# A change to a kernel

A Trainium2 kernel in Tile. Each change is traced through the code before it is run; then its result is given, and at the end why.

## The inputs

From the reference program:

~~~python
D_MODEL = 1024
BATCH = 1
SEQ = 2048
DEPTH = 1
MEM_LEN = 256
HEAD_DIM = 64
CHUNK = 128
A_GROUPS = 4
A_WIDTH = D_MODEL // 2
A_GROUP_W = A_WIDTH // A_GROUPS
SWA_HEADS = 4
SWA_KV_HEADS = 2
SWA_WIDTH = SWA_HEADS * HEAD_DIM
SWA_KV_WIDTH = SWA_KV_HEADS * HEAD_DIM
WINDOW = 128
MEM_HEADS = 4
MEM_WIDTH = MEM_HEADS * HEAD_DIM
MIX_WIDTH = A_WIDTH + SWA_WIDTH + MEM_WIDTH
IN_WIDTH = 2 * A_WIDTH + SWA_WIDTH + 2 * SWA_KV_WIDTH + MEM_WIDTH + MIX_WIDTH
N_BUCKETS = 32
MAX_DISTANCE = 128
EPS = 1e-6
NEG = -1e30
kernel_name = "hymba_gmlp_swa_sink_memxattn_layer"
_drawn_inputs = setup_inputs
def setup_inputs(seed: int = 0) -> dict:
    key = jax.random.key(seed)
    ks = jax.random.split(key, 16)
    f32 = jnp.float32
    x = jax.random.normal(ks[0], (BATCH, SEQ, D_MODEL), f32)
    mem = jax.random.normal(ks[1], (BATCH, MEM_LEN, D_MODEL), f32)
    pre_norm_g = 1.0 + 0.05 * jax.random.normal(ks[2], (DEPTH, D_MODEL), f32)
    post_norm_g = 1.0 + 0.05 * jax.random.normal(ks[3], (DEPTH, D_MODEL), f32)
    mem_norm_g = 1.0 + 0.05 * jax.random.normal(ks[4], (DEPTH, D_MODEL), f32)
    w_in = jax.random.normal(ks[5], (DEPTH, D_MODEL, IN_WIDTH), f32) * D_MODEL ** -0.5
    w_mem_kv = jax.random.normal(ks[6], (DEPTH, D_MODEL, 2 * MEM_WIDTH), f32) * D_MODEL ** -0.5
    v_norm_g = 1.0 + 0.05 * jax.random.normal(ks[7], (DEPTH, A_WIDTH), f32)
    v_norm_b = 0.02 * jax.random.normal(ks[8], (DEPTH, A_WIDTH), f32)
    w_spatial = jax.random.normal(ks[9], (DEPTH, A_GROUPS, CHUNK, CHUNK), f32) * CHUNK ** -0.5
    b_spatial = 1.0 + 0.1 * jax.random.normal(ks[10], (DEPTH, A_GROUPS, CHUNK), f32)
    attn_sinks = 0.5 * jax.random.normal(ks[11], (DEPTH, SWA_HEADS), f32)
    rel_bias = 0.5 * jax.random.normal(ks[12], (N_BUCKETS, SWA_HEADS), f32)
    w_out = jax.random.normal(ks[13], (DEPTH, MIX_WIDTH, D_MODEL), f32) * MIX_WIDTH ** -0.5
    return {"x": x, "mem": mem, "pre_norm_g": pre_norm_g, "post_norm_g": post_norm_g,
            "mem_norm_g": mem_norm_g, "w_in": w_in, "w_mem_kv": w_mem_kv,
            "v_norm_g": v_norm_g, "v_norm_b": v_norm_b, "w_spatial": w_spatial,
            "b_spatial": b_spatial, "attn_sinks": attn_sinks, "rel_bias": rel_bias,
            "w_out": w_out}
def setup_inputs(seed=0):
    import zlib
    import numpy as np
    out = dict(_drawn_inputs(seed))
    spreads = {}
    factors = {'mem_norm_g': 8.0,
     'v_norm_g': 16.544,
     'v_norm_b': 42.891,
     'attn_sinks': 64.0,
     'b_spatial': 5.411,
     'rel_bias': 8.0}
    for name, (base, spread) in spreads.items():
        noise = np.random.default_rng([zlib.crc32(name.encode()), seed]).standard_normal(out[name].shape)
        drawn = base * np.exp(spread * noise) if base else spread * noise
        out[name] = __import__('jax').numpy.asarray(drawn.astype(out[name].dtype))
    for name, factor in factors.items():
        out[name] = (out[name] * factor).astype(out[name].dtype)
    return out
~~~

## The kernel

This version passes the check below. Parts that the changes do not touch are left out, as marked.

~~~python
import math
from contextlib import ExitStack, contextmanager
import concourse.bass as bass
import concourse.tile as tile
from concourse import mybir
from concourse.masks import make_identity
from concourse._compat import with_exitstack
F32 = mybir.dt.float32
F32R = mybir.dt.float32r
AF = mybir.ActivationFunctionType
ALU = mybir.AluOpType
AX = mybir.AxisListType
P = 128
D = 1024
KC = D // P
SEQ = 2048
TS = 512
NT = SEQ // TS
MEM = 256
EPS = 1e-6
NEG = -1e30
GELU_A = 0.044715
GELU_C = math.sqrt(2.0 / math.pi)
SCRATCH = 1024
SCALE = 64 ** -0.5
U_V, U_SV, U_K, U_Q, U_MQ, U_Z, U_U, U_O, U_MK, U_MV = 0, 4, 5, 6, 8, 10, 18, 22, 30, 32
N_UNITS = 34
W_OPS = ("B11", "B21", "B22", "T1", "T2", "T3", "T4")
STORE_AFTER = 6
TURN_SLOT = 30
A_SLOTS0, A_SLOTS = (14, 5, 8, 13, 35, 8, 11), (7, 5, 8, 13, 27, 7, 11)
@with_exitstack
def kernel_body(
    ctx: ExitStack,
# ... lines 35 to 48 left out
):
    nc = tc.nc
    PSUM = bass.MemoryType.PSUM
    hp = ctx.enter_context(tc.tile_pool(name="hp", bufs=1))
    wp = ctx.enter_context(tc.tile_pool(name="wp", bufs=4))
    phase = ctx.enter_context(ExitStack())
    cp = phase.enter_context(tc.tile_pool(name="cp", bufs=1))
    sp = phase.enter_context(tc.tile_pool(name="sp", bufs=2))
    tiny = phase.enter_context(tc.tile_pool(name="tiny", bufs=2))
    ps_mm = ctx.enter_context(tc.tile_pool(name="ps_mm", bufs=4, space=PSUM))
    ps_t = ctx.enter_context(tc.tile_pool(name="ps_t", bufs=4, space=PSUM))
    dram = ctx.enter_context(tc.tile_pool(name="dram", bufs=1, space=bass.MemoryType.DRAM))
    ctx.enter_context(tc.manual_schedule(engines={mybir.EngineType.PE, mybir.EngineType.SP}))
    def f32(ap):
        return ap.bitcast(F32)
    def split(hi, lo, src, lo_engine=None):
        nc.scalar.copy(hi, src)
        (lo_engine or nc.vector).tensor_tensor(lo, src, f32(hi), ALU.subtract)
    order = []
    for t in range(NT):
        order += [(U_V + j, t) for j in range(4)] + [(U_SV, t), (U_K, t), (U_Q, t), (U_Q + 1, t)]
        order += [(U_MQ, t), (U_MQ + 1, t), (U_Z + 4, t), (U_Z + 5, t)]
        if t == 0:
            order += [(U_MK, t), (U_MK + 1, t), (U_MV, t), (U_MV + 1, t)]
        order += [(U_U, t), (U_Z, t), (U_U + 1, t), (U_Z + 1, t), (U_Z + 6, t), (U_Z + 7, t),
                  (U_U + 2, t), (U_Z + 2, t), (U_U + 3, t), (U_Z + 3, t)]
    order += [("T2", 0), ("T2", 1), ("T3", 0), ("T3", 1)]
    ready = {}
    split_d = dram.tile([U_O, P, 2, D], F32, name="split_d")
    stored_at = {u: 1 if u < U_SV else NT if u < U_MQ else 0 for u in range(U_O)}
    wo_d = {op: dram.tile([2, P, 2, D], F32, name=f"wo_{op}") for op in W_OPS}
    yd = dram.tile([NT, KC, P, TS], F32, name="yd")
    sums_d = {n: dram.tile([4, P, TS], F32, name=f"sd_{n}") for n in ("S1", "S4")}
    made, stores = set(), []
    def raw_tile(name, shape=(P, D)):
        return wp.tile(list(shape), F32, tag="wraw", name=name, bufs=3)
    def load_unit(i):
        u, t = order[i]
        if u in wo_d or t > stored_at.get(u, 0):
            return
        raws[i] = raw_tile(f"wraw_{t}_{u}")
        for c in (slice(0, 512), slice(512, D)) if i == 0 else (slice(0, D),):
            nc.sync.dma_start(raws[i][:, c], wst[u][:, c])
            yield
    def split_unit(i):
        u, t = order[i]
        w = wp.tile([P, 2, D], F32R, tag="whl", name=f"whl_{t}_{u}")
        ready[u, t] = w
        if i not in raws:
            nc.sync.dma_start(f32(w), wo_d[u][t] if u in wo_d else split_d[u])
            return
        raw = raws.pop(i)
        for c in (slice(0, 512), slice(512, D)) if i == 0 else (slice(0, D),):
            split(w[:, 0, c], w[:, 1, c], raw[:, c], nc.vector if (i % 3 == 2 and i > 14) or i == 0 else nc.gpsimd)
        if stored_at.get(u) == t:
            stores.append((i, u, w))
    raws, loaded, halved = {}, [0], [0]
    def weight_unit(u, t):
        i = order.index((u, t))
        while halved[0] < min(i + 4, len(order)):
            if loaded[0] == halved[0]:
                list(load_unit(loaded[0]))
                loaded[0] += 1
            split_unit(halved[0])
            halved[0] += 1
        while loaded[0] < min(i + 5, len(order)):
            list(load_unit(loaded[0]))
            loaded[0] += 1
        while stores and stores[0][0] <= i:
            _, v, w = stores.pop(0)
            nc.sync.dma_start(split_d[v], f32(w))
        return ready.pop((u, t))
    def rms_rstd(ss, n, eps, name, tag=""):
        c = ss.shape[-1]
        a = tiny.tile([P, c], F32, tag=f"rs_a{c}", name=f"rsa_{name}")
        nc.vector.tensor_scalar(a, ss, 1.0 / n, eps, ALU.mult, ALU.add)
        r = tiny.tile([P, c], F32, tag=f"rs_r{c}{tag}", name=f"rsr_{name}")
        nc.gpsimd.tensor_tensor(r, a, mhalf[:, :c], ALU.pow)
        return r
    hTs = [hp.tile([P, 2, KC, TS], F32R, name=f"hT{i}") for i in range(2)]
    ident = cp.tile([P, P], F32, name="ident")
    make_identity(nc, ident)
    turn = cp.tile([P, P], F32, name="turn")
    nc.gpsimd.memset(turn, 0.0)
    nc.gpsimd.affine_select(turn, turn, [[1, P]], ALU.not_equal, 1.0, base=1 - P, channel_multiplier=1)
    mhalf = tiny.tile([P, 4], F32, tag="mhalf", name="mhalf", bufs=1)
    nc.vector.memset(mhalf, -0.5)
    colt = tiny.tile([P, 24], F32, tag="colt", name="colt", bufs=1)
    nc.scalar.dma_start(colt, cols)
    rel_t = tiny.tile([33, 4], F32, tag="rel_t", name="rel_t", bufs=1)
    hot_t = sp.tile([33, 383], F32, tag="xk", name="hot_t", bufs=2)
    nc.scalar.dma_start(rel_t, rel)
    nc.scalar.dma_start(hot_t, hot)
    warm = ps_t.tile([P, P], F32, tag="t", name="warm")
    for _ in range(8):
        nc.tensor.matmul(warm, ident, ident, start=True, stop=True)
    g_pre, g_mem = colt[:, 0:8], colt[:, 8:16]
    def token_stats(t):
        ss = tiny.tile([P, 4], F32, tag="ss", name=f"ss_{t}")
        for i in range(4):
            if t > 0:
                xs = raw_tile(f"xs_{t}_{i}")
            elif i % 2 == 0:
                xp = sp.tile([P, 2, D], F32, tag="vhat", name=f"xp_{i}", bufs=1)
            if t == 0:
                xs = xp[:, i % 2, :]
            r0 = t * TS + i * P
            nc.sync.dma_start(xs, x[r0 : r0 + P, :])
            nc.scalar.activation(xs, xs, AF.Square, accum_out=ss[:, i : i + 1])
            if i < 3:
                yield
        yield rms_rstd(ss, D, EPS, f"x{t}", "x")
    def along(rstd, t):
        bc = ps_t.tile([P, TS], F32, tag="t", name=f"bc_{t}")
        for i in range(4):
            nc.tensor.matmul(bc[:, i * P : (i + 1) * P], rstd[:, i : i + 1].broadcast_to([P, P]),
                             ident, start=True, stop=True)
        bcs = sp.tile([P, TS], F32, tag="bcs", name=f"bcs_{t}", bufs=2)
        nc.vector.tensor_copy(bcs, bc)
        return bcs
    def split_h(xk, t, k, bcs):
        hT = hTs[t % 2]
        g = g_pre[:, k : k + 1]
        if bcs is None:
            nc.scalar.mul(hT[:, 0, k, :], xk, g)
            nc.vector.scalar_tensor_tensor(hT[:, 1, k, :], xk, g, f32(hT[:, 0, k, :]), ALU.mult, ALU.subtract)
        else:
            nc.vector.scalar_tensor_tensor(xk, xk, g, bcs, ALU.mult, ALU.mult)
            split(hT[:, 0, k, :], hT[:, 1, k, :], xk)
    def load_h(t, k, bcs):
        xk = sp.tile([P, TS], F32, tag="xk", name=f"xk_{t}_{k}", bufs=2)
        nc.sync.dma_start(xk, xT[t, k])
        split_h(xk, t, k, bcs)
    late = {}
    def group(w, t, tag, pool=None, slot=None, scaled=True):
        ps = (pool or ps_mm).tile([P, TS], F32, tag="t" if pool else "mm", name=f"g_{tag}")
        n = 0
        hT = hTs[t % 2]
        for k in range(KC):
            for wi, hi in ((0, 0), (0, 1), (1, 0)):
                nc.tensor.matmul(ps, w[:, wi, k * P : (k + 1) * P], hT[:, hi, k, :],
                                 start=(n == 0), stop=(n == 3 * KC - 1))
                n += 1
            if slot and k % 2 and k < KC - 1:
                slot(k // 2)
        if t == 0 and scaled:
            sc = sp.tile([P, TS], F32, tag="a", name=f"sc_{tag}", bufs=3)
            nc.vector.tensor_tensor(sc, ps, late["bcs"], ALU.mult)
            ps = sc
        return ps
    wsp = cp.tile([P, 4, P], F32, name="wsp")
    bsp_t = sp.tile([P, 512], F32, tag="xk", name="bsp_t", bufs=2)
    sink_bc = tiny.tile([P, 4], F32, tag="sink_bc", name="sink_bc", bufs=1)
    ones = cp.tile([P, P], F32, name="ones")
    addend = cp.tile([P, 4, P], F32, name="addend")
    g_v = tiny.tile([P, 4], F32, tag="g_v", name="g_v", bufs=1)
    bias = cp.tile([P, 4, 256], F32, name="bias")
    vec_d = dram.tile([4, 383], F32, name="vec_d")
    def load_constants():
        nc.sync.dma_start(wsp, wspT)
        nc.sync.dma_start(bsp_t, bsp.broadcast_to([P, 512]))
        nc.sync.dma_start(sink_bc, sinks.broadcast_to([P, 4]))
        nc.vector.memset(ones, 1.0)
        nc.vector.tensor_scalar(g_v, colt[:, 16:20], 0.25, None, ALU.mult)
        nc.gpsimd.affine_select(wsp, wsp, [[0, 4], [1, P]], ALU.is_ge, 0.0, base=0, channel_multiplier=-1)
    def bias_constants():
        ad = ps_t.tile([P, 4, P], F32, tag="t", name="ad")
        nc.tensor.matmul(ad, ones, wsp, start=True, stop=True)
        for g in range(4):
            nc.vector.scalar_tensor_tensor(addend[:, g, :], ad[:, g, :], colt[:, 20 + g : 21 + g],
                                           bsp_t[:, g * P : (g + 1) * P], ALU.mult, ALU.add)
        nc.vector.tensor_scalar(addend, addend, 0.25, None, ALU.mult)
    def bias_vector():
        bv = ps_t.tile([4, 383], F32, tag="t", name="bv")
        nc.tensor.matmul(bv, rel_t, hot_t, start=True, stop=True)
        bvs = sp.tile([4, 383], F32, tag="e", name="bvs", bufs=3)
        nc.scalar.copy(bvs, bv)
        nc.scalar.dma_start(vec_d, bvs)
    def bias_rows():
        src = bass.AP(tensor=vec_d.tensor, offset=vec_d.offset, ap=[[1, P], [383, 4], [1, 256]])
        late["rows"] = sp.tile([P, 4, 256], F32, tag="O", name="bias_rows", bufs=1)
        nc.sync.dma_start(late["rows"], src)
    def bias_turned():
        for i in range(2):
            hs = slice(2 * i, 2 * i + 2)
            bt = ps_t.tile([P, 2, 256], F32, tag="t", name=f"bt_{i}")
            nc.tensor.matmul(bt, turn, late["rows"][:, hs, :], start=True, stop=True)
            nc.scalar.copy(bias[:, hs, :], bt)
    MK = cp.tile([P, 4, 2, MEM], F32R, name="MK")
    MV = cp.tile([P, 2, 4, 2, 64], F32R, name="MV")
    def prep_memory():
        mts = []
        for i in range(2):
            mts.append(sp.tile([P, 4, MEM], F32, tag=f"S{2 + i}", name=f"mt_{i}", bufs=1))
            nc.sync.dma_start(mts[i], memT[:, 4 * i : 4 * i + 4, :])
        ssm = tiny.tile([P, 2], F32, tag="ssm", name="ssm", bufs=1)
# ... lines 245 to 257 left out
    def memory_along():
        bc = ps_t.tile([P, MEM], F32, tag="t", name="bc_mem")
        for i in range(2):
            nc.tensor.matmul(bc[:, i * P : (i + 1) * P], late["rstd_mem"][:, i : i + 1].broadcast_to([P, P]),
                             ident, start=True, stop=True)
        late["bcs_mem"] = sp.tile([P, MEM], F32, tag="oh", name="bcs_mem", bufs=1)
        nc.scalar.mul(late["bcs_mem"], bc, SCALE)
    def project_memory(mT, slot):
        for u in range(4):
            w = weight_unit((U_MK if u < 2 else U_MV) + u % 2, 0)
            ps = ps_mm.tile([P, MEM], F32, tag="mm", name=f"gm_{u}")
# ... lines 269 to 278 left out
            if u < 2:
                mks = sp.tile([P, MEM], F32, tag="e", name=f"mks_{u}", bufs=3)
# ... lines 281 to 286 left out
            else:
                mvs = sp.tile([P, MEM], F32, tag="e", name=f"mvs_{u}", bufs=3)
                nc.scalar.copy(mvs, ps)
                late[u] = mvs
    def turn_values(u):
        tp = ps_mm.tile([P, 2, 2, 64], F32, tag="mm", name=f"mvt_{u}")
        for i in range(2):
            nc.tensor.transpose(tp[:, i].rearrange("p a b -> p (a b)"), late[u][:, i * P : (i + 1) * P], ident)
        hs = slice(2 * (u - 2), 2 * (u - 2) + 2)
        for i in range(2):
            r, hi = late["rstd_mem"][:, i : i + 1], MV[:, i, hs, 0, :]
            nc.scalar.mul(hi, tp[:, i], r)
            nc.vector.scalar_tensor_tensor(MV[:, i, hs, 1, :], tp[:, i], r, f32(hi), ALU.mult, ALU.subtract)
    KK = cp.tile([P, 2, 2, P + TS], F32R, name="KK")
    SV = cp.tile([P, 5, 2, 2, 64], F32R, name="SV")
    def split_heads(ps, tag, shape_tag):
        S = sp.tile([P, 2, TS], F32R, tag=shape_tag, name=f"S_{tag}", bufs=1)
        for e in range(2):
            src = ps[64 * e : 64 * e + 64, :]
            nc.scalar.copy(S[0:64, e, :], src)
            nc.vector.tensor_tensor(S[64:128, e, :], src, f32(S[0:64, e, :]), ALU.subtract)
        return S
    def window_unit(t, c, S, O, done):
        tag = f"b{t}_{c}"
        first = t == 0 and c == 0
        scale = late["rstd_q"][:, c : c + 1] if t == 0 else SCALE
        Lc = sp.tile([P, 4, P + 4], F32, tag="L", name=f"Lc_{tag}", bufs=4)
        nm = tiny.tile([P, 4], F32, tag="nm4", name=f"nm_{tag}")
        den = tiny.tile([P, 4], F32, tag="den4", name=f"den_{tag}")
        nc.vector.tensor_copy(Lc[:, :, P], sink_bc)
        for kv in range(2):
            hs = slice(2 * kv, 2 * kv + 2)
            lg = ps_t.tile([P, 2, 256], F32, tag="t", name=f"l_{tag}_{kv}")
# ... lines 320 to 326 left out
            L = sp.tile([P, 2, 256], F32, tag="L", name=f"L_{tag}_{kv}", bufs=4)
# ... lines 328 to 336 left out
        tp = ps_t.tile([P, 4, P], F32, tag="t", name=f"tp_{tag}")
        for h in range(4):
            nc.tensor.transpose(tp[:, h, :], Lc[:, h, :P], ident)
        own = sp.tile([P, 2, 4, P], F32R, tag="pT", name=f"po_{tag}")
        split(own[:, 0], own[:, 1], tp)
        if not first:
            prev = sp.tile([P, 2, 4, P], F32R, tag="pT", name=f"pp_{tag}")
# ... lines 344 to 349 left out
        o = ps_t.tile([P, 2, 256], F32, tag="t", name=f"o_{tag}")
# ... lines 351 to 356 left out
        oh = sp.tile([64, 2, 256], F32, tag="oh", name=f"oh_{tag}", bufs=1)
# ... lines 358 to 362 left out
    def memory_unit(t, h, cc, S, O, done):
        tag = f"c{t}_{h}_{cc}"
        lg = ps_t.tile([P, 2, 256], F32, tag="t", name=f"l_{tag}")
# ... lines 366 to 370 left out
        p = sp.tile([P, 2, 256], F32, tag="L", name=f"L_{tag}", bufs=4)
        nm = tiny.tile([P, 2], F32, tag="nm", name=f"nm_{tag}", bufs=4)
        den = tiny.tile([P, 2], F32, tag="den", name=f"den_{tag}", bufs=4)
# ... lines 374 to 383 left out
        tp = ps_t.tile([P, 2, 256], F32, tag="t", name=f"tp_{tag}")
# ... lines 385 to 387 left out
        pT = sp.tile([P, 2, 2, 256], F32R, tag="pT", name=f"pT_{tag}")
        split(pT[:, 0], pT[:, 1], tp)
        yield
        o = ps_t.tile([P, 256], F32, tag="t", name=f"o_{tag}")
        for n, (s, j) in enumerate(((0, 0), (0, 1), (1, 0), (1, 1))):
            nc.tensor.matmul(o, MV[:, j, h].rearrange("p a b -> p (a b)"), pT[:, s, j, :], start=(n == 0), stop=(n == 3))
        oh = sp.tile([64, 256], F32, tag="oh", name=f"oh_{tag}", bufs=1)
        nc.scalar.copy(oh, o[64:128, :])
        r0 = 64 * (h % 2)
        nc.vector.tensor_tensor(O()[r0 : r0 + 64, h // 2, 2 * cc * P : 2 * (cc + 1) * P], o[0:64, :], oh, ALU.add)
        done()
    def gelu2(ps, tag, out_tag, bufs):
        e = sp.tile([P, TS], F32, tag="e", name=f"e_{tag}", bufs=3)
        nc.scalar.activation(e, ps, AF.Square, scale=math.sqrt(GELU_A))
        nc.vector.scalar_tensor_tensor(e, e, 1.0, ps, ALU.add, ALU.mult)
        nc.scalar.activation(e, e, AF.Tanh, scale=GELU_C)
        G = sp.tile([P, TS], F32, tag=out_tag, name=f"G_{tag}", bufs=bufs)
        nc.vector.scalar_tensor_tensor(G, e, 1.0, ps, ALU.add, ALU.mult)
        return G
    def silu2(ps, tag, out_tag, bufs):
        G = sp.tile([P, TS], F32, tag=out_tag, name=f"Z_{tag}", bufs=bufs)
        nc.scalar.activation(G, ps, AF.Tanh, scale=0.5)
        nc.vector.scalar_tensor_tensor(G, G, 1.0, ps, ALU.add, ALU.mult)
        return G
    tick, stores_due = [0], []
    def store_later(dst, src, slots=STORE_AFTER):
        stores_due.append((tick[0] + slots, dst, src))
    def flush_stores(everything=False):
        for s in [s for s in stores_due if everything or s[0] <= tick[0]]:
            stores_due.remove(s)
            nc.sync.dma_start(s[1], s[2])
    def minus(out, a, b):
        nc.vector.tensor_tensor(out, a, b, ALU.subtract)
    @contextmanager
    def behind():
        now = tc.cur_priority
        tc.cur_priority = now + 2000
        yield
        tc.cur_priority = now
    def weight_operands(j, place):
        r, n = {}, {}
        def load(block):
            r[block] = raw_tile(f"wo_{block}_{j}")
            nc.sync.dma_start(r[block], wst[U_O + {"11": 0, "21": 2, "12": 4, "22": 6}[block] + j])
        def operand(op, raw, half):
            i = n.setdefault(op, len(n) % 4)
            w = place[:, :, 2 * i : 2 * i + 2, :]
            with behind():
                split(w[:, 0, half], w[:, 1, half], r[raw][:, half * 512 : half * 512 + 512])
            if half:
                store_later(wo_d[op][j], f32(w).rearrange("p s k n -> p s (k n)"))
        def difference(new, a, b, at, half):
            c = slice(half * 512, half * 512 + 512)
            r[new] = r[at]
            with behind():
                minus(r[new][:, c], r[a][:, c], r[b][:, c])
        def halves(s, f, *args):
            return [(s + half, lambda half=half: f(*args, half)) for half in range(2)]
        yield 2, lambda: (load("11"), load("12"))
        yield from halves(6, operand, "B11", "11")
        yield from halves(9, difference, "T1", "12", "11", "11")
        yield 10, lambda: load("22")
        yield from halves(13, operand, "T1", "T1")
        yield from halves(16, difference, "T3", "22", "12", "12")
        yield from halves(19, operand, "B22", "22")
        yield from halves(22, operand, "T3", "T3")
        yield from halves(25, difference, "T2", "22", "T1", "22")
        yield 27, lambda: load("21")
        yield from halves(29, operand, "T2", "T2")
        yield from halves(32, operand, "B21", "21")
        yield from halves(35, difference, "T4", "21", "T2", "21")
        yield from halves(38, operand, "T4", "T4")
    def first_sums(place):
        def some(k, s):
            r = {}
            def load(block):
                r[block] = raw_tile(f"ya_{block}_{k}", (P, 2, TS))
                t, k0 = int(block[0]) - 1, 4 * (int(block[1]) - 1) + k
                nc.sync.dma_start(r[block], yd[t, k0 : k0 + 2].rearrange("k p n -> p k n"))
            def out(name, src):
                store_later(sums_d[name][k : k + 2].rearrange("k p n -> p k n"), src)
            def operand(i, block, half):
                with behind():
                    split(place[:, 0, 4 * i + k + half, :], place[:, 1, 4 * i + k + half, :], r[block][:, half])
            def combine(into, a, b, op, half):
                with behind():
                    nc.vector.tensor_tensor(r[into][:, half], r[a][:, half], r[b][:, half], op)
            def halves(s, f, *args):
                return [(s + half, lambda half=half: f(*args, half)) for half in range(2)]
            yield s, lambda: [load(b) for b in ("11", "21", "22")]
            yield from halves(s + 4, combine, "21", "11", "21", ALU.subtract)
            yield from halves(s + 6, operand, 1, "21")
            yield from halves(s + 8, combine, "22", "22", "21", ALU.subtract)
            yield from halves(s + 10, operand, 0, "22")
            yield s + 11, lambda: load("12")
            yield from halves(s + 12, combine, "11", "22", "11", ALU.add)
            yield s + 14, lambda: out("S1", r["11"])
            yield from halves(s + 16, combine, "12", "12", "22", ALU.subtract)
            yield s + 18, lambda: out("S4", r["12"])
        yield from some(0, 4)
        yield from some(2, 31)
    for t in range(NT):
        hT = hTs[t % 2]
        vps = [ps_mm.tile([P, TS], F32, tag="mm", name=f"v_{t}_{i}") for i in range(4)]
        if t == 0:
            xj = []
            for j in range(4):
                xj.append(sp.tile([P, 2, TS], F32, tag=f"S{j}", name=f"xj_{j}", bufs=1))
                for n, _ in enumerate(load_unit(j)):
                    ks = slice(n, n + 1) if j == 0 else slice(0, 2)
                    nc.sync.dma_start(xj[j][:, ks], xT[t, 2 * j : 2 * j + 2][ks].rearrange("k p n -> p k n"))
            loaded[0] = 4
            stats = token_stats(t)
            next(stats)
            next(stats)
        for j in range(4):
            if t == 0:
                for kk in range(2):
                    split_h(xj[j][:, kk, :], t, 2 * j + kk, None)
            w = weight_unit(U_V + j, t)
            if t == 0 and j in (1, 2):
                late["rstd"] = next(stats)
            passes = [(hi, wi, kk) for hi, wi in ((0, 0), (1, 0), (0, 1)) for kk in range(2)]
            if t == 0 and j == 0:
                passes.sort(key=lambda p: p[2])
            by_bank = j == 3 or (j == 0 and t > 0)
            steps = [(i, *s) for i in range(4) for s in passes] if by_bank else [(i, *s) for s in passes for i in range(4)]
            for i, hi, wi, kk in steps:
                nc.tensor.matmul(vps[i], hT[:, hi, 2 * j + kk, i * P : (i + 1) * P],
                                 w[:, wi, kk * 512 : (kk + 1) * 512],
                                 start=(j == 0 and (hi, wi, kk) == passes[0]),
                                 stop=(j == 3 and (hi, wi, kk) == passes[-1]))
            tick[0] += 4
            flush_stores()
            if t == 0 and j == 0:
                bias_vector()
            if t == 0 and j == 1:
                bias_rows()
            if t == 0 and j == 3:
                load_constants()
                prep = prep_memory()
                next(prep)
        vhat = sp.tile([P, 4, 4, P], F32, tag="vhat", name=f"vhat_{t}", bufs=1)
        for i in range(4):
            v = vps[i]
            if t == 0:
                v = sp.tile([P, TS], F32, tag="a", name=f"sc_v{i}", bufs=3)
                nc.scalar.activation(v, vps[i], AF.Copy, scale=late["rstd"][:, i : i + 1])
            G = gelu2(v, f"v{t}_{i}", "G", 2)
            st = tiny.tile([P, 4, 6], F32, tag="st", name=f"st_{t}_{i}")
            mv = tiny.tile([P, 4, 2], F32, tag="mv", name=f"mv_{t}_{i}")
            for g in range(4):
                nc.vector.bn_stats(st[:, g, :], G[:, g * P : (g + 1) * P])
            for g in range(4):
                nc.vector.bn_aggr(mv[:, g, :], st[:, g, :])
            rv = rms_rstd(mv[:, :, 1], 1, 4 * EPS, f"v{t}_{i}")
            nb = tiny.tile([P, 4], F32, tag="nb", name=f"nb_{t}_{i}")
            nc.vector.scalar_tensor_tensor(nb, mv[:, :, 0], -1.0, rv, ALU.mult, ALU.mult)
            for g in range(4):
                nc.scalar.activation(vhat[:, i, g, :], G[:, g * P : (g + 1) * P], AF.Identity,
                                     bias=nb[:, g : g + 1], scale=rv[:, g : g + 1])
        if t == 0:
            zero = sp.tile([P, 256], F32, tag="oh", name="zero", bufs=1)
# ... lines 551 to 553 left out
        else:
            nc.vector.tensor_copy(KK[:, :, :, 0:P], f32(KK[:, :, :, TS : TS + P]))
            nc.gpsimd.tensor_copy(SV[:, 0], f32(SV[:, 4]))
        def rstd_along(i):
            if t == 0 and i == 2:
                late["bcs"] = along(late["rstd"], t)
                late["rstd_q"] = tiny.tile([P, 4], F32, tag="rstd_q", name="rstd_q", bufs=1)
                nc.vector.tensor_scalar(late["rstd_q"], late["rstd"], SCALE, None, ALU.mult)
        svs = group(weight_unit(U_SV, t), t, f"sv{t}", ps_t, rstd_along)
        if t > 0:
            ps, svs = svs, sp.tile([P, TS], F32, tag="e", name=f"svs_{t}", bufs=3)
            nc.scalar.copy(svs, ps)
        ps = group(weight_unit(U_K, t), t, f"k{t}", ps_t)
        for kv in range(2):
            src = ps[64 * kv : 64 * kv + 64, :]
            split(KK[0:64, kv, 0, P:], KK[0:64, kv, 1, P:], src)
            nc.scalar.copy(KK[64:128, kv, :, P:], f32(KK[0:64, kv, :, P:]))
        def values(i):
            if i == 0:
                tp = ps_t.tile([P, 4, 2, 64], F32, tag="t", name=f"svt_{t}")
                for c in range(4):
                    nc.tensor.transpose(tp[:, c].rearrange("p a b -> p (a b)"), svs[:, c * P : (c + 1) * P], ident)
                split(SV[:, 1:5, :, 0, :], SV[:, 1:5, :, 1, :], tp)
        q0 = group(weight_unit(U_Q, t), t, f"q{t}_0", slot=values, scaled=False)
        SB, SC, O, ZB = [split_heads(q0, f"q{t}_0", "S0")], [], {}, {}
        if t == 0:
            bias_constants()
            bias_turned()
        def out_tile(name):
            if name not in O:
                O[name] = sp.tile([P, 2, TS], F32, tag="O", name=f"O{name}_{t}", bufs=1)
            return O[name]
        def finish(name, k, z):
            for i in range(2):
                nc.vector.scalar_tensor_tensor(ZB[z + i], O[name][:, i, :], 0.5, ZB[z + i], ALU.mult, ALU.mult)
                store_later(yd[t, k + i], ZB[z + i])
        def unit(n):
            if n < 4:
                return window_unit(t, n, SB, out_tile("B"), (lambda: finish("B", 4, 0)) if n == 3 else (lambda: None))
            h, cc = divmod(n - 4, 2)
            return memory_unit(t, h, cc, SC[h // 2], lambda: out_tile("C"),
                               (lambda: finish("C", 6, 2)) if n == 11 else (lambda: None))
        stages = {}
        for n in range(12):
            aw, dw, bw, cw, am, bm, cm = A_SLOTS if t else A_SLOTS0
            a, b, c = (aw + dw * n, bw, cw) if n < 4 else (am + 3 * (n - 4), bm, cm)
            for d, stage in ((0, 2), (b, 1), (c, 0)):
                stages.setdefault(a + d, []).append((stage, n))
        running = {}
        at = [0]
        n_slots = 60 if t else 68
        jobs = {}
        if t + 1 < NT:
            def stats_next():
                late["next"] = next(gen)
            def along_next():
                late["bcs_next"] = along(late["next"], t + 1)
            gen = token_stats(t + 1)
            s_stats, s_along, step = (n_slots - 25, n_slots - 15, 1.6) if t else (n_slots - 20, n_slots - 10, 1)
            for i in range(4):
                jobs.setdefault(s_stats + 2 * i, []).append(stats_next)
            jobs.setdefault(s_along, []).append(along_next)
            for k in range(KC):
                jobs.setdefault(s_along + 1 + int(step * k), []).append(lambda k=k: load_h(t + 1, k, late["bcs_next"]))
        if t:
            for s, job in first_sums(hTs[0]) if t == NT - 1 else weight_operands(t - 1, hTs[1 - t % 2]):
                jobs.setdefault(s, []).append(job)
        def slot(_=None):
            tick[0] += 1
            flush_stores()
            for job in jobs.pop(at[0], []):
                job()
            for stage, n in sorted(stages.pop(at[0], [])):
                if stage == 2:
                    running[n] = unit(n)
                next(running[n], None)
            if t == 0 and at[0] == TURN_SLOT:
                turn_values(3)
            at[0] += 1
        def slotted(u, tag, scaled=True):
            ps = group(weight_unit(u, t), t, tag, slot=slot, scaled=scaled)
            return ps
        SB.append(split_heads(slotted(U_Q + 1, f"q{t}_1", False), f"q{t}_1", "S1"))
        slot()
        for i in range(2):
            if t == 0:
                late["mT"] = next(prep)
            SC.append(split_heads(slotted(U_MQ + i, f"mq{t}_{i}", False), f"mq{t}_{i}", f"S{2 + i}"))
            slot()
        def gate_bc(i):
            ps = slotted(U_Z + 4 + i, f"z{t}_{4 + i}")
            ZB[i] = silu2(ps, f"z{t}_{4 + i}", "ZB", 2)
            slot()
        def gate_a(g):
            U = gelu2(slotted(U_U + g, f"u{t}_{g}"), f"u{t}_{g}", "G", 2)
            pg = ps_t.tile([P, 4, P], F32, tag="t", name=f"sg_{t}_{g}")
            for i in range(4):
                nc.tensor.matmul(pg[:, i, :], vhat[:, i, g, :], wsp[:, g, :], start=True, stop=True)
            a = sp.tile([P, 4, P], F32, tag="a", name=f"a_{t}_{g}", bufs=3)
# ... lines 653 to 657 left out
            Z = silu2(slotted(U_Z + g, f"z{t}_{g}"), f"z{t}_{g}", "G", 2)
# ... lines 659 to 673 left out
    def place(i, half):
        return hTs[i][:, :, 4 * half : 4 * half + 4, :]
    def load_operand(op, i, half):
        for j in range(2):
            nc.sync.dma_start(f32(hTs[i][:, :, 4 * half + 2 * j : 4 * half + 2 * j + 2, :]),
                              wo_d[op][j].rearrange("p s (k n) -> p s k n", k=2))
        return place(i, half)
# ... lines 681 to 683 left out
    B11 = load_operand("B11", 1, 0)
    flush_stores(True)
    phase.close()
    p2 = ctx.enter_context(tc.tile_pool(name="p2", bufs=1))
    tiny2 = ctx.enter_context(tc.tile_pool(name="tiny2", bufs=2))
    gpost_bc = p2.tile([P, D], F32, name="gpost_bc")
    mhalf2 = tiny2.tile([P, 4], F32, tag="mhalf2", name="mhalf2", bufs=1)
    nc.vector.memset(mhalf2, -0.5)
    def rows(w):
        return lambda s, k: w[:, s, k, :]
    def pieces(ws):
        return lambda s, k: ws[k // 2][:, s, (k % 2) * 512 : (k % 2) * 512 + 512]
    ctx.enter_context(tc.manual_schedule(engines={getattr(mybir.EngineType, e) for e in ("PE", "SP", "DVE", "Activation", "Pool")}))
    lo, hi = slice(0, 512), slice(512, D)
    yraw, yops, held = {}, {}, {}
    def load_y(n, p):
        a = p2.tile([P, 4, TS], F32, tag=f"y{PLACES[p][n]}", name=f"y{n}_{p}")
        src = sums_d[n] if n in sums_d else yd[2 * p + int(n[0]) - 1, 4 * (int(n[1]) - 1) : 4 * int(n[1])]
        nc.sync.dma_start(a, src.rearrange("k p n -> p k n"))
        yraw[n, p] = a
    PLACES = ({"11": 0, "12": 1, "S1": 2, "22": 3, "S4": 4}, {"11": 0, "22": 1, "21": 2, "12": 3, "S2": 4})
    def combine(new, a, op, b, p, half, into=None):
        ks = slice(2 * half, 2 * half + 2)
        if (new, p) not in yraw:
            yraw[new, p] = yraw[into, p] if into else p2.tile([P, 4, TS], F32, tag=f"y{PLACES[p][new]}", name=f"y{new}_{p}")
        nc.vector.tensor_tensor(yraw[new, p][:, ks], yraw[a, p][:, ks], yraw[b, p][:, ks], op)
    def rounded(name, p, half):
        if half == 0:
            yops[name, p] = p2.tile([P, 2, 4, TS], F32R, tag="yop", name=f"yop_{name}_{p}", bufs=2)
        ks = slice(2 * half, 2 * half + 2)
        nc.scalar.copy(yops[name, p][:, 0, ks], yraw[name, p][:, ks])
    def rest(name, p, half):
        ks = slice(2 * half, 2 * half + 2)
        w = yops[name, p]
        nc.vector.tensor_tensor(w[:, 1, ks], yraw[name, p][:, ks], f32(w[:, 0, ks]), ALU.subtract)
    def squares(o, c, ss, col):
        junk = p2.tile([P, 512], F32, tag="junk", name="junk")
        nc.scalar.activation(junk, o[:, c], AF.Square, accum_out=ss[:, col : col + 1])
    def times_g(o, c):
        nc.vector.tensor_tensor(o[:, c], o[:, c], gpost_bc[:, c], ALU.mult)
    n_xr = [0]
    def residual_load(t, m):
        if n_xr[0] % 4 == 3:
            xr = p2.tile([P, D], F32, tag="xr", name=f"xr_{t}_{m}")
        else:
            xr = raw_tile(f"xr_{t}_{m}")
        n_xr[0] += 1
        nc.sync.dma_start(xr, x[t * TS + m * P : t * TS + (m + 1) * P, :])
        held["xr", t, m] = xr
    def row_scale(ss, t, m):
        a = tiny2.tile([P, 1], F32, tag="a1", name=f"a1_{t}_{m}", bufs=4)
        nc.vector.tensor_scalar(a, ss[:, 0:1], 1.0 / D, EPS, ALU.mult, ALU.add)
        nc.vector.scalar_tensor_tensor(a, ss[:, 1:2], 1.0 / D, a, ALU.mult, ALU.add)
        r = tiny2.tile([P, 1], F32, tag="r1", name=f"r1_{t}_{m}", bufs=4)
        nc.gpsimd.tensor_tensor(r, a, mhalf2[:, 0:1], ALU.pow)
        held["r", t, m] = r
    def rows_end(o, t, m, c=slice(0, D)):
        xr = held["xr", t, m]
        nc.vector.scalar_tensor_tensor(o[:, c], o[:, c], held["r", t, m], xr[:, c], ALU.mult, ALU.add)
    def rows_out(o, t, m, c=slice(0, D), queue=None):
        (queue or nc.sync).dma_start(out[t * TS + m * P : t * TS + (m + 1) * P, c], o[:, c])
    work = {}
    def at(step, f, *args):
        work.setdefault(step, []).append((f, args))
    A, B = {}, {"B11": rows(B11), "T2": pieces(T2), "T3": pieces(T3)}
    def weights(op, i, half):
        B[op] = rows(load_operand(op, i, half))
    at(0, weights, "B21", 1, 1)
    for n in ("11", "12"):
        at(0, load_y, n, 0)
    at(0, lambda: nc.sync.dma_start(gpost_bc, gpost.broadcast_to([P, D])))
    at(0, load_y, "S1", 0)
    at(7, weights, "T1", 0, 0)
    at(8, load_y, "22", 0)
    at(8, weights, "T4", 0, 1)
    at(11, weights, "B22", 1, 0)
    at(12, load_y, "S4", 0)
    at(12, load_y, "11", 1)
    at(13, load_y, "22", 1)
    at(15, load_y, "21", 1)
    at(19, load_y, "12", 1)
    at(27, weights, "B11", 1, 0)
    at(39, weights, "B22", 1, 0)
    for i in range(4):
        at((4, 6, 7, 9)[i], rounded, ("11", "12")[i // 2], 0, i % 2)
# ... lines 769 to 775 left out
    for half in range(2):
        at(17 + half, combine, "S3", "11", ALU.subtract, "21", 1, half, "21")
        at(22 + half, combine, "S2", "22", ALU.subtract, "S3", 1, half)
        for name, s in (("S2", 24), ("S3", 28), ("11", 32), ("12", 36)):
            at(s + half, rounded, name, 1, half)
            at(s + half, rest, name, 1, half)
        at(34 + half, combine, "S1", "S2", ALU.add, "11", 1, half, "S3")
        at(42 + half, combine, "S4", "12", ALU.subtract, "S2", 1, half, "12")
    osa, osb, ssa, ssb = ([[None] * 4, [None] * 4] for _ in range(4))
    def end_of(rows_of, ss_of, p, t, m, s):
        at(s, lambda: rows_end(rows_of[p][m], t, m))
        at(s + 1, lambda: rows_out(rows_of[p][m], t, m))
    for m in range(4):
        for p in range(2):
            for t, s in ((2 * p + 1, 19 + m), (2 * p, (26 if p == 0 else 23) + m)):
                at(28 * p + s, residual_load, t, m)
            end_of(osb, ssb, p, 2 * p + 1, m, 28 * p + (26 if p == 0 else 22) + m)
        end_of(osa, ssa, 0, 0, m, (30, 31, 32, 33)[m])
        if m < 2:
            end_of(osa, ssa, 1, 2, m, 28 + 26 + m)
    def do_work(step, now):
        for f, args in work.pop(step, []):
            if (f is rounded) == now:
                f(*args)
            else:
                work.setdefault(step, []).append((f, args))
    def product(a, w, banks, first):
        for m in range(4):
            n = 0
            for k in range(4):
                for s, v in ((0, 0), (0, 1), (1, 0)):
                    nc.tensor.matmul(banks[m], a(s, k)[:, m * P : (m + 1) * P], w(v, k),
                                     start=first and n == 0, stop=n == 11, skip_group_check=not first)
                    n += 1
            yield m
    def y_rows(name, p):
        if p == 0 and name in ("S2", "S3"):
            return rows(place(0, 0 if name == "S2" else 1))
        return rows(yops[name, p])
    step = 0
    for p in range(2):
        ta, tb = 2 * p, 2 * p + 1
        oa = osa[p] = [p2.tile([P, D], F32, tag=f"oa{m}", name=f"oa{m}_{p}") for m in range(4)]
        ob = osb[p] = [p2.tile([P, D], F32, tag=f"ob{m}", name=f"ob{m}_{p}") for m in range(4)]
        sa = ssa[p] = [tiny2.tile([P, 2], F32, tag=f"ssa{m}", name=f"ssa{m}_{p}") for m in range(4)]
        sb = ssb[p] = [tiny2.tile([P, 2], F32, tag=f"ssb{m}", name=f"ssb{m}_{p}") for m in range(4)]
        p6 = [o[:, lo] for o in ob]
        X = Y = Z = None
        for name, w in (("S2", "T2"), ("S3", "T3"), ("11", "B11"), ("12", "B21"), ("S1", "T1"), ("22", "T4"), ("S4", "B22")):
            first = name in ("S2", "11", "S1", "22")
            if name in ("S2", "22"):
                X = [ps_t.tile([P, 512], F32, tag="t", name=f"X{m}_{p}_{name}") for m in range(4)]
            if name in ("11", "S1"):
                Y = [ps_mm.tile([P, 512], F32, tag="mm", name=f"Y{m}_{p}_{name}") for m in range(4)]
            banks = X if name in ("S2", "S3", "22") else Y
            for m in product(y_rows(name, p), B[w], banks, first):
# ... lines 832 to 839 left out
                elif name == "S3":
                    nc.scalar.copy(ob[m][:, hi], c)
                    do_work(step, True)
                elif name == "11":
                    do_work(step, True)
                    nc.vector.tensor_tensor(oa[m][:, hi], c, p6[m], ALU.add)
                    nc.vector.tensor_tensor(ob[m][:, lo], c, ob[m][:, hi], ALU.add)
                elif name == "12":
                    nc.scalar.copy(oa[m][:, lo], c)
                    do_work(step, True)
                    squares(oa[m], lo, sa[m], 0)
                else:
                    o, cs, ss, into = {"S1": (ob[m], hi, sb[m], lo), "22": (ob[m], lo, sb[m], lo),
                                       "S4": (oa[m], hi, sa[m], hi)}[name]
                    do_work(step, True)
                    nc.vector.tensor_tensor(o[:, cs], c, o[:, into], ALU.add)
                    squares(o, cs, ss, int(cs is hi))
                do_work(step, False)
                if name == "12":
                    times_g(oa[m], lo)
                elif name in ("S1", "22", "S4"):
                    if name == "22":
                        row_scale(sb[m], tb, m)
                    elif name == "S4":
                        row_scale(sa[m], ta, m)
                    times_g(o, cs)
                step += 1
    rows_end(osa[1][2], 2, 2)
    rows_out(osa[1][2], 2, 2)
    for c, q in ((lo, nc.sync), (hi, nc.scalar)):
        rows_end(osa[1][3], 2, 3, c)
        rows_out(osa[1][3], 2, 3, c, q)
    for s in sorted(work):
        do_work(s, False)
_ORDER = ["x", "xT", "mem", "memT", "wst", "cols", "gpost", "wspT", "bsp", "sinks", "rel", "hot"]
def _bucket_pattern():
# ... lines 876 to 886 left out
    hot[n_buckets, ~valid] = NEG
    return hot
def kernel(**inputs):
    import numpy as np
    import concourse.bacc as bacc
    from concourse.bass_utils import run_bass_kernel_spmd
    a = {k: np.asarray(v) for k, v in inputs.items()}
    x = a["x"][0]
    mem = a["mem"][0]
    w_in, w_mem, w_out = a["w_in"][0], a["w_mem_kv"][0], a["w_out"][0]
    def by_rows(w):
        return w.reshape(KC, P, w.shape[1]).transpose(1, 0, 2)
    def channels(w, c0):
        return by_rows(w[:, c0 : c0 + P]).reshape(P, D)
    def row_pairs(w, c0, j):
        return by_rows(w[:, c0 : c0 + 512])[:, 2 * j : 2 * j + 2].reshape(P, D)
# ... lines 903 to 908 left out
    def column(v):
        return v.reshape(-1, P).T
# ... lines 911 to 927 left out
    args = [nc.dram_tensor(n, v.shape, mybir.dt.from_np(v.dtype), kind="ExternalInput").ap()
            for n, v in arrays.items()]
    args.append(nc.dram_tensor("out", (SEQ, D), F32, kind="ExternalOutput").ap())
# ... lines 931 to 935 left out
~~~

## The check

Each version is built for the chip and then run in the instruction-level simulator with its race detector on. The run must end, and the outputs must be finite and agree with the reference within bounds. A version can fail by a data race, a semaphore race, a deadlock, NaN or inf, wrong values, a read of memory that it has not written, or a refusal by the build. The simulator fills memory that was never written with NaN and refuses most reads of bytes that still belong to an earlier tile. Tile gives a tile its slot at its first write; tiles of one tag take their slots in the order in which the code first writes them, while other ready work may be reordered; a deadlock over slots is found when the kernel is built.

## Change 1, to the kernel above

~~~diff
--- before.py
+++ after.py
@@ -28,7 +28,7 @@
 W_OPS = ("B11", "B21", "B22", "T1", "T2", "T3", "T4")
 STORE_AFTER = 6
 TURN_SLOT = 30
-A_SLOTS0, A_SLOTS = (14, 5, 8, 13, 35, 8, 11), (7, 5, 8, 13, 27, 7, 11)
+A_SLOTS0, A_SLOTS = (14, 5, 8, 13, 35, 7, 11), (7, 5, 8, 13, 27, 7, 11)
 @with_exitstack
 def kernel_body(
     ctx: ExitStack,
@@ -75,7 +75,7 @@
     order += [("T2", 0), ("T2", 1), ("T3", 0), ("T3", 1)]
     ready = {}
     split_d = dram.tile([U_O, P, 2, D], F32, name="split_d")
-    stored_at = {u: 1 if u < U_SV else NT if u < U_MQ else 0 for u in range(U_O)}
+    stored_at = {u: 1 if u < U_SV else 2 if u < U_MQ else 0 for u in range(U_O)}
     wo_d = {op: dram.tile([2, P, 2, D], F32, name=f"wo_{op}") for op in W_OPS}
     yd = dram.tile([NT, KC, P, TS], F32, name="yd")
     sums_d = {n: dram.tile([4, P, TS], F32, name=f"sd_{n}") for n in ("S1", "S4")}
@@ -145,15 +145,23 @@
     g_pre, g_mem = colt[:, 0:8], colt[:, 8:16]
     def token_stats(t):
         ss = tiny.tile([P, 4], F32, tag="ss", name=f"ss_{t}")
+        if t > 0:
+            parts = tiny.tile([P, 2, 4], F32, tag="ss2", name=f"ss2_{t}")
+            for i in range(4):
+                for c in range(2):
+                    xs = sp.tile([P, TS], F32, tag="xk", name=f"xs_{t}_{i}_{c}", bufs=2)
+                    nc.sync.dma_start(xs, x[t * TS + i * P : t * TS + (i + 1) * P, c * 512 : c * 512 + 512])
+                    nc.scalar.activation(xs, xs, AF.Square, accum_out=parts[:, c, i : i + 1])
+                    if i < 3 or c == 0:
+                        yield
+            nc.vector.tensor_tensor(ss, parts[:, 0], parts[:, 1], ALU.add)
+            yield rms_rstd(ss, D, EPS, f"x{t}", "x")
+            return
         for i in range(4):
-            if t > 0:
-                xs = raw_tile(f"xs_{t}_{i}")
-            elif i % 2 == 0:
+            if i % 2 == 0:
                 xp = sp.tile([P, 2, D], F32, tag="vhat", name=f"xp_{i}", bufs=1)
-            if t == 0:
-                xs = xp[:, i % 2, :]
-            r0 = t * TS + i * P
-            nc.sync.dma_start(xs, x[r0 : r0 + P, :])
+            xs = xp[:, i % 2, :]
+            nc.sync.dma_start(xs, x[i * P : (i + 1) * P, :])
             nc.scalar.activation(xs, xs, AF.Square, accum_out=ss[:, i : i + 1])
             if i < 3:
                 yield
@@ -465,7 +473,7 @@
                 t, k0 = int(block[0]) - 1, 4 * (int(block[1]) - 1) + k
                 nc.sync.dma_start(r[block], yd[t, k0 : k0 + 2].rearrange("k p n -> p k n"))
             def out(name, src):
-                store_later(sums_d[name][k : k + 2].rearrange("k p n -> p k n"), src)
+                store_later(sums_d[name][k : k + 2].rearrange("k p n -> p k n"), src, 4)
             def operand(i, block, half):
                 with behind():
                     split(place[:, 0, 4 * i + k + half, :], place[:, 1, 4 * i + k + half, :], r[block][:, half])
@@ -484,10 +492,33 @@
             yield s + 14, lambda: out("S1", r["11"])
             yield from halves(s + 16, combine, "12", "12", "22", ALU.subtract)
             yield s + 18, lambda: out("S4", r["12"])
-        yield from some(0, 4)
-        yield from some(2, 31)
+        yield from some(0, -26)
+        yield from some(2, -4)
     for t in range(NT):
         hT = hTs[t % 2]
+        n_slots = 60 if t else 68
+        jobs = {}
+        if t + 1 < NT:
+            def stats_next():
+                late["next"] = next(gen)
+            def along_next():
+                late["bcs_next"] = along(late["next"], t + 1)
+            gen = token_stats(t + 1)
+            s_stats, s_along, step = (n_slots - 33, n_slots - 15, 1.6) if t else (n_slots - 28, n_slots - 10, 1)
+            for i in range(8):
+                jobs.setdefault(s_stats + 2 * i, []).append(stats_next)
+            jobs.setdefault(s_along, []).append(along_next)
+            for k in range(KC):
+                jobs.setdefault(s_along + 1 + int(step * k), []).append(lambda k=k: load_h(t + 1, k, late["bcs_next"]))
+        if t:
+            for s, job in first_sums(hTs[0]) if t == NT - 1 else weight_operands(t - 1, hTs[1 - t % 2]):
+                jobs.setdefault(s, []).append(job)
+        def run_jobs(first, last):
+            for s in range(first, last):
+                for job in jobs.pop(s, []):
+                    job()
+            tick[0] += 4
+            flush_stores()
         vps = [ps_mm.tile([P, TS], F32, tag="mm", name=f"v_{t}_{i}") for i in range(4)]
         if t == 0:
             xj = []
@@ -517,8 +548,7 @@
                                  w[:, wi, kk * 512 : (kk + 1) * 512],
                                  start=(j == 0 and (hi, wi, kk) == passes[0]),
                                  stop=(j == 3 and (hi, wi, kk) == passes[-1]))
-            tick[0] += 4
-            flush_stores()
+            run_jobs(4 * j - 28, 4 * j - 24)
             if t == 0 and j == 0:
                 bias_vector()
             if t == 0 and j == 1:
@@ -563,19 +593,22 @@
         if t > 0:
             ps, svs = svs, sp.tile([P, TS], F32, tag="e", name=f"svs_{t}", bufs=3)
             nc.scalar.copy(svs, ps)
+        run_jobs(-12, -8)
         ps = group(weight_unit(U_K, t), t, f"k{t}", ps_t)
         for kv in range(2):
             src = ps[64 * kv : 64 * kv + 64, :]
             split(KK[0:64, kv, 0, P:], KK[0:64, kv, 1, P:], src)
             nc.scalar.copy(KK[64:128, kv, :, P:], f32(KK[0:64, kv, :, P:]))
+        run_jobs(-8, -4)
         def values(i):
-            if i == 0:
+            if i == (t == 0):
                 tp = ps_t.tile([P, 4, 2, 64], F32, tag="t", name=f"svt_{t}")
                 for c in range(4):
                     nc.tensor.transpose(tp[:, c].rearrange("p a b -> p (a b)"), svs[:, c * P : (c + 1) * P], ident)
                 split(SV[:, 1:5, :, 0, :], SV[:, 1:5, :, 1, :], tp)
         q0 = group(weight_unit(U_Q, t), t, f"q{t}_0", slot=values, scaled=False)
         SB, SC, O, ZB = [split_heads(q0, f"q{t}_0", "S0")], [], {}, {}
+        run_jobs(-4, 0)
         if t == 0:
             bias_constants()
             bias_turned()
@@ -601,23 +634,6 @@
                 stages.setdefault(a + d, []).append((stage, n))
         running = {}
         at = [0]
-        n_slots = 60 if t else 68
-        jobs = {}
-        if t + 1 < NT:
-            def stats_next():
-                late["next"] = next(gen)
-            def along_next():
-                late["bcs_next"] = along(late["next"], t + 1)
-            gen = token_stats(t + 1)
-            s_stats, s_along, step = (n_slots - 25, n_slots - 15, 1.6) if t else (n_slots - 20, n_slots - 10, 1)
-            for i in range(4):
-                jobs.setdefault(s_stats + 2 * i, []).append(stats_next)
-            jobs.setdefault(s_along, []).append(along_next)
-            for k in range(KC):
-                jobs.setdefault(s_along + 1 + int(step * k), []).append(lambda k=k: load_h(t + 1, k, late["bcs_next"]))
-        if t:
-            for s, job in first_sums(hTs[0]) if t == NT - 1 else weight_operands(t - 1, hTs[1 - t % 2]):
-                jobs.setdefault(s, []).append(job)
         def slot(_=None):
             tick[0] += 1
             flush_stores()
@@ -739,9 +755,10 @@
         held["r", t, m] = r
     def rows_end(o, t, m, c=slice(0, D)):
         xr = held["xr", t, m]
-        nc.vector.scalar_tensor_tensor(o[:, c], o[:, c], held["r", t, m], xr[:, c], ALU.mult, ALU.add)
-    def rows_out(o, t, m, c=slice(0, D), queue=None):
-        (queue or nc.sync).dma_start(out[t * TS + m * P : t * TS + (m + 1) * P, c], o[:, c])
+        held["out", t, m] = into = xr if t < 2 else o
+        nc.vector.scalar_tensor_tensor(into[:, c], o[:, c], held["r", t, m], xr[:, c], ALU.mult, ALU.add)
+    def rows_out(t, m, c=slice(0, D), queue=None):
+        (queue or nc.sync).dma_start(out[t * TS + m * P : t * TS + (m + 1) * P, c], held["out", t, m][:, c])
     work = {}
     def at(step, f, *args):
         work.setdefault(step, []).append((f, args))
@@ -762,7 +779,7 @@
     at(13, load_y, "22", 1)
     at(15, load_y, "21", 1)
     at(19, load_y, "12", 1)
-    at(27, weights, "B11", 1, 0)
+    at(29, weights, "B11", 1, 0)
     at(39, weights, "B22", 1, 0)
     for i in range(4):
         at((4, 6, 7, 9)[i], rounded, ("11", "12")[i // 2], 0, i % 2)
@@ -784,15 +801,17 @@
     osa, osb, ssa, ssb = ([[None] * 4, [None] * 4] for _ in range(4))
     def end_of(rows_of, ss_of, p, t, m, s):
         at(s, lambda: rows_end(rows_of[p][m], t, m))
-        at(s + 1, lambda: rows_out(rows_of[p][m], t, m))
+        at(s + 1, lambda: rows_out(t, m))
     for m in range(4):
-        for p in range(2):
-            for t, s in ((2 * p + 1, 19 + m), (2 * p, (26 if p == 0 else 23) + m)):
-                at(28 * p + s, residual_load, t, m)
-            end_of(osb, ssb, p, 2 * p + 1, m, 28 * p + (26 if p == 0 else 22) + m)
-        end_of(osa, ssa, 0, 0, m, (30, 31, 32, 33)[m])
+        at(19 + m, residual_load, 1, m)
+        end_of(osb, ssb, 0, 1, m, 26 + m)
+        at(30 + m, residual_load, 0, m)
+        end_of(osa, ssa, 0, 0, m, (34, 35, 36, 37)[m])
+        at(47 + m, residual_load, 3, m)
+        end_of(osb, ssb, 1, 3, m, 50 + m)
+        at(51 + m, residual_load, 2, m)
         if m < 2:
-            end_of(osa, ssa, 1, 2, m, 28 + 26 + m)
+            end_of(osa, ssa, 1, 2, m, 54 + m)
     def do_work(step, now):
         for f, args in work.pop(step, []):
             if (f is rounded) == now:
@@ -865,10 +884,10 @@
                     times_g(o, cs)
                 step += 1
     rows_end(osa[1][2], 2, 2)
-    rows_out(osa[1][2], 2, 2)
+    rows_out(2, 2)
     for c, q in ((lo, nc.sync), (hi, nc.scalar)):
         rows_end(osa[1][3], 2, 3, c)
-        rows_out(osa[1][3], 2, 3, c, q)
+        rows_out(2, 3, c, q)
     for s in sorted(work):
         do_work(s, False)
 _ORDER = ["x", "xT", "mem", "memT", "wst", "cols", "gpost", "wspT", "bsp", "sinks", "rel", "hot"]
~~~

### Trace

1. The diff in order.
- `A_SLOTS0`: memory-unit middle stage at t=0 moves from offset 8 to 7 (tags pT, ps_t).
- `stored_at`: units 4..7 are stored at t=2 and reloaded from `split_d` at t=3 (tags wraw, whl).
- `token_stats`: for t>0, eight half-row pieces in tag xk replace four wraw tiles. New tile `ss2` is [P,2,4].
- `first_sums`: starts at -26 and -4, with store delay 4.
- The jobs dictionary is built at the top of each t. `run_jobs` runs after each V pass, after SV, after K and after q0.
- `values`: fires at call 1 when t=0.
- `rows_end`: writes into `xr` for t<2. `rows_out` reads `held["out"]`.
- Residual loads, row ends and the second B11 load are rescheduled.

2. Middle stage at t=0. Memory starts are 35, 38, ..., 56. The middles are 42, 45, ..., 63 and the ends are 46, 49, ..., 67, inside 68 slots. Window n=3 has its middle at 37 and its end at 42. Can slot 42 need three pT tiles? `sorted` runs stage 0 (window end) before stage 1 (memory n=4), so the readers of `own` and `prev` come first in the PE order. Next, pT of n=6 at 48 follows the end of n=4 at 46, and the last, n=11 at 63, follows the end of n=9 at 61. Two slots suffice. MV is complete at slot 30, before the first end at 46. The left-out unit lines stay undecided.

3. Units 4..7. At t=2, `load_unit` tests 2 > 2, which is false, so raws are loaded and split, and `stored_at.get(u) == t` appends the store. The store is issued in `weight_unit` for that i. The whl slot is wanted only by i+4, which is split in the next call, so on SP the store precedes any reload of that slot. At t=3, 3 > 2 returns early and `split_unit` reads `split_d[u]`. The SV reload is issued at U_V+1 of t=3, a whole round after its store, and the tracked DRAM tile orders the pair. Shape [P,2,D] agrees on both sides.

4. Generator count. Yields follow (0,0), (0,1), ..., (2,1) and (3,0), seven in all. The eighth `next` does (3,1), adds the halves and yields the rstd. Eight jobs run: slots 40..54 at t=0, and 27..41 for t=1,2. `along_next` at 58 or 45 therefore receives the rstd, not None. `parts[:, c, i]` is filled for all eight columns before the add. DVE reads two SBUF [P,4] operands over the same partitions, which is legal.

5. The xk tag. Its order is `hot_t`, `bsp_t`, then the stats pieces. `bsp_t` is last read in `bias_constants`, before slot 0, and `hot_t` in `bias_vector`. Each piece is freed by its own Square, and `load_h` starts at 59 or 46. With two slots, SP waits only on work already written in the code. The t=0 path keeps its old addresses. `ss2` adds about 64 bytes per partition over two buffers, which is small growth.

6. Do the early jobs all run, in order? The ranges are [-28,-24), [-24,-20), [-20,-16), [-16,-12), [-12,-8), [-8,-4), [-4,0). They are contiguous, so every negative key is popped. For t=1,2 `weight_operands` has no key below 2, so nothing is pulled forward. The closures `gen`, `late` and `jobs` are rebound only after the previous round consumed its keys (the last is 57 of 60, or 66 of 68).

7. `some(0, -26)` at t=3. Three raws load at -26. "21" becomes 11-21 at -22,-21, is split at -20,-19 and is last read at -18,-17. The fourth raw, "12", loads at -15, so a slot is free by then. "11" is updated at -14,-13. S1 is queued at -12 and flushed at the end of [-12,-8), because `tick[0] += 4` meets delay 4. "12" is updated at -10,-9. S4 is queued at -8 and flushed at the end of [-8,-4).

8. Does `some(2, -4)` need slots whose stores come later on SP? Its three loads run in [-4,0), after both flushes, and "22" was last read at -9. All three slots can be freed by earlier instructions. Its fourth load at slot 7 follows the last use of "21" at 5. Its stores leave at slots 14 and 18. No weight unit of t=3 takes wraw: units 0..3 were stored at t=1, 4..7 at t=2 and the rest at t=0. There is no cycle.

9. Data for those sums. The blocks read yd[0] and yd[1], whose stores were flushed before t=3. The operands go to `hTs[0]`. Round 3 multiplies from `hTs[1]`, and round 2's reads of `hTs[0]` are all in the code before -20. Rows 4i+k+half cover 0..7 for k=0,2. `behind()` changes priority, not the tracked dependence.

10. `values` at t=0. `group` calls the slot function with 0, 1, 2, and 1 == True holds, so it fires once. For t>0, 0 == False holds. `svs` is written before q0 starts. SV is first used by a window unit after slot 0.

11. Residual slots. Tags cycle wraw ×3, then xr. Loads for t=1 come at 19..22, with ends at 26..29 and outs at 27..30. Loads for t=0 at 30..33 each reuse a slot whose out was issued three steps earlier on SP. Ends are at 34..37 and outs at 35..38. Loads for t=3 at 47..50 follow those outs. Loads for t=2 at 51..54 reuse tiles whose ends are at 50..53, each one step earlier; for t≥2 the DMA reads `o`, so `xr` is free after its end.

12. Scales. `row_scale` for t=1 is at 20..23 and for t=0 at 24..27; for t=3 at 48..51 and for t=2 at 52..55. Ends at 26, 34, 50 and 54 all come later. r1 has four buffers: r(0,0) on Pool at 24 waits for the DVE read at 26. DVE reaches 26 without needing r(0,0), whose own read is at 34. r(3,0) at 48 follows the end at 34; r(2,0) at 52 follows the end at 50. No circle forms.

13. Output rows reused by p=1. `ob` of t=1 is last read at 26+m, and now no DMA reads it. The printed uses of p=1 `ob` begin from S2 at 28+m (the copy itself lies in left-out lines). `oa` of t=0 is last read at 34+m, and its first printed p=1 write is "11" at 36+m. The margin is two steps in both. `into` = `xr` is an elementwise in-place on in1 at equal addresses, and the out DMA depends on that write. For (2,3), `held["out"]` is `o` for both halves.

14. B11 at step 29 goes to `hTs[1]` half 0. B22's last use is step 27, and B11 is looked up when "11" begins at 36. B22 is reloaded at 39 after the last matmuls of "11". The order is sound.

15. Weighing: no printed line gives a missing write, a lost edge or a slot circle. The riskiest new access is `some(2, -4)` taking three wraw slots; the S4 flush closing [-8,-4) covers it. The next is in-place `xr`, covered by outs at 27..30 before loads at 30..33. The left-out unit bodies and the S2 evacuation remain a small doubt. The forecast is that the version passes.

Verdict before the run: it passes the check (chance of passing: 87 in 100).

### Result

The version passed the check. It also gave the right result on a Trainium2 chip.

## Why change 1 passed

A near version deadlocked:

~~~text
DeadlockException: Deadlock detected!
Tile ya_22_2_5037 (needed by I-5038, InstDMACopy from kernel.py::474) is waiting for a slot of tag 'wraw' of pool 'wp' (bufs=3); all of that tag's slots are held by ya_11_2_5033, ya_12_0_4857, ya_21_2_5035.
If the tiles on a line above must be live at the same time, raise bufs= for their tag or give some of them another tag.
  line 950, in kernel: with tile.TileContext(nc, schedule_with_timeline_sim=True) as tc:
~~~

From that version to this one:

~~~diff
--- before.py
+++ after.py
@@ -494,5 +494,5 @@
             yield s + 18, lambda: out("S4", r["12"])
         yield from some(0, -26)
-        yield from some(2, -6)
+        yield from some(2, -4)
     for t in range(NT):
         hT = hTs[t % 2]
@@ -807,5 +807,5 @@
         end_of(osb, ssb, 0, 1, m, 26 + m)
         at(30 + m, residual_load, 0, m)
-        end_of(osa, ssa, 0, 0, m, (34, 35, 38, 39)[m])
+        end_of(osa, ssa, 0, 0, m, (34, 35, 36, 37)[m])
         at(47 + m, residual_load, 3, m)
         end_of(osb, ssb, 1, 3, m, 50 + m)
~~~

The place most likely to break is the early `wraw` traffic at t=3. The tag has three slots, and SP runs in code order under the manual schedule. `yield from some(0, -26)` queues the S4 store of raw "12" at -26 + 18 = -8, with delay 4. The `tick[0] += 4` and `flush_stores()` at the end of the [-8,-4) range issue it. With `some(2, -4)`, the three new loads run in [-4,0), after that store on SP, so each slot can come free from work already issued.

The near version had `some(2, -6)`. `run_jobs` runs all jobs of [-8,-4) and flushes only afterwards, so its three loads came before the S4 store. Two took the free slots, `ya_11_2` and `ya_21_2`. `ya_22_2` then needed the slot of `ya_12_0`, whose store stood behind that load on the same queue. The message names these same three holders and this waiter.

The deciding rule is that a slot must be releasable without instructions that stand behind the waiting one on its in-order queue. It comes from the code's in-order SP schedule and flush placement, together with the message; no skill page is needed. The near version gave no program, so nothing of it reached a chip. The diff's other hunk concerns different tiles, which the message does not name. With ends of t=0 at 38 and 39 for m=2 and 3, `rows_end` would stand in `do_work(step, False)`, behind the p=1 write of `oa[m][:, hi]` for "11" at the same step on DVE. By the code (inferred, not run alone) that is a second circle, over the single slots of `oa2` and `oa3`, and 36 and 37 remove it.

The trace in hindsight. Step 8 decided it, using the flush times of step 7: the three loads "run in [-4,0), after both flushes", and "22" was last read at -9. Step 15 named this access as the riskiest, and the near version's message confirms it. The recount agrees: jobs at -12 and -8 for the stores, the fourth load at slot 7, stores leaving at 14 and 18, seven yields before the rstd, and residual loads at 30..33 behind outs at 27..30. Steps 2 and 13 leaned partly on left-out lines, the unit bodies and the S2 evacuation, and step 15 kept them as a doubt. The pass in the simulator and the right result on the chip settle those doubts for this version.

To carry over. When loads into a full tag are moved earlier on an in-order queue, check that every store that releases a slot is issued before the load that needs it, counting the batch's flush at its end and not the job's nominal slot.
